# A change to a kernel

A Trainium2 kernel in Tile. Each change is traced through the code before it is run; then its result is given, and at the end why.

## The inputs

From the reference program:

~~~python
D_MODEL = 1024
BATCH = 1
SEQ = 256
DEPTH = 2
D_MIX = D_MODEL
GLA_HEADS = 4
GLA_DK = 64
GLA_DV = 128
GLA_QK = GLA_HEADS * GLA_DK
GLA_WIDTH = GLA_HEADS * GLA_DV
GLA_LOWRANK = 16
GLA_TAU = 16.0
GLA_CHUNK = 64
SSD_HEADS = 8
SSD_HEADDIM = 64
SSD_WIDTH = SSD_HEADS * SSD_HEADDIM
SSD_GROUPS = 2
SSD_STATE = 64
SSD_BC = SSD_GROUPS * SSD_STATE
SSD_CONV = 4
SSD_CONV_DIM = SSD_WIDTH + 2 * SSD_BC
SSD_CHUNK = 128
D_FF = 3584
N_EXPERTS = 8
TOP_K = 2
EPS = 1e-6
IN_SIZES = (GLA_QK, GLA_QK, GLA_WIDTH, GLA_WIDTH, GLA_LOWRANK,
            SSD_WIDTH, SSD_WIDTH, SSD_BC, SSD_BC, SSD_HEADS)
IN_SPLITS = [int(s) for s in np.cumsum(IN_SIZES)[:-1]]
D_IN_PROJ = int(sum(IN_SIZES))
kernel_name = "hybrid_gla_ssd_adaln_moe_trunk"
~~~

The reference program's inputs, by name, type and shape:

~~~text
x: float32 [1, 256, 1024]
c: float32 [1, 1024]
ada_w: float32 [2, 1024, 6144]
ada_b: float32 [2, 6144]
norm1_w: float32 [2, 1024]
w_in: float32 [2, 1024, 2840]
gla_a_w: float32 [2, 16, 256]
gla_a_b: float32 [2, 256]
gla_norm_w: float32 [2, 128]
conv_w: float32 [2, 4, 768]
conv_b: float32 [2, 768]
dt_bias: float32 [2, 8]
a_log: float32 [2, 8]
d_skip: float32 [2, 8]
ssd_norm_w: float32 [2, 512]
w_out: float32 [2, 1024, 1024]
norm2_w: float32 [2, 1024]
ffn_w_gate: float32 [1, 1024, 3584]
ffn_w_up: float32 [1, 1024, 3584]
ffn_w_down: float32 [1, 3584, 1024]
router_w: float32 [1, 1024, 8]
moe_w_gate: float32 [1, 8, 1024, 3584]
moe_w_up: float32 [1, 8, 1024, 3584]
moe_w_down: float32 [1, 8, 3584, 1024]
final_norm_w: float32 [1024]
~~~

## The kernel

This version passes the check below. Parts that the changes do not touch are left out, as marked.

~~~python
from collections import deque
from contextlib import ExitStack
import concourse.bass as bass
import concourse.tile as tile
from concourse import mybir
from concourse._compat import with_exitstack
F = mybir.dt.float32
R = mybir.dt.float32r
BF = mybir.dt.bfloat16
I32 = mybir.dt.int32
U32 = mybir.dt.uint32
AF = mybir.ActivationFunctionType
OP = mybir.AluOpType
AX = mybir.AxisListType
P = 128
D = 1024
DK = D // P
NL = 2
FF = 3584
FC = 512
NFC = FF // FC
# ... lines 22 to 28 stand in the diff
@with_exitstack
def trunk(ctx: ExitStack, tc: tile.TileContext, a: dict, out: bass.AP):
    nc = tc.nc
    pe, dve, act, pool, sp = nc.tensor, nc.vector, nc.scalar, nc.gpsimd, nc.sync
    const = ctx.enter_context(tc.tile_pool(name="const", bufs=1))
    wpool = ctx.enter_context(tc.tile_pool(name="wpool", bufs=NH))
    main = ctx.enter_context(tc.tile_pool(name="main", bufs=1))
    psum = ctx.enter_context(tc.tile_pool(name="psum", bufs=1, space=bass.MemoryType.PSUM))
    ctx.enter_context(tc.manual_schedule())
    uid = [0]
    def nm(s):
        uid[0] += 1
        return f"{s}_{uid[0]}"
    def ps_mm():
        return psum.tile([P, 512], F, name=nm("mm"), tag="mm", bufs=3)
    def ps_t():
        return psum.tile([P, 512], F, name=nm("pt"), tag="t", bufs=1)
    turn = [0]
    def ps_y(tag):
        return psum.tile([P, 512], F, name=nm("y"), tag=f"y{tag}", bufs=2)
    def ps_pair():
        turn[0] ^= 1
        return [ps_y(turn[0]), ps_y(turn[0])]
# ... lines 52 to 66 stand in the diff
            if kind == "bar":
                continue
            if kind == "ada":
                l, j, k = what
                view = a["ada_w"][l, k * 256:(k + 1) * 256, j * D:(j + 1) * D].rearrange("(k p) n -> p k n", p=P)
            elif kind == "adah":
                l, j, hf, k = what
                c0 = j * D + hf * 512
# ... lines 75 to 85 stand in the diff
            raws[i] = r
            n += 1
    def split_half(r, shape, i):
        n = shape[0] // 2
        src = r[:, i * n:(i + 1) * n]
        h = wpool.tile([P, n] + shape[1:], R, name=nm("wh"), tag="wh", bufs=NH)
        act.activation(h, src, AF.Copy)
        lo = wpool.tile([P, n] + shape[1:], R, name=nm("wl"), tag="wl", bufs=NH)
        dve.tensor_tensor(lo, src, h.bitcast(F), op=OP.subtract)
        return i * n, n, h, lo
    def fill(limit=99):
        while limit and state["out"] < NH and state["next"] < len(plan):
            i = state["next"]
            kind, what, shape = plan[i]
            if kind == "bar":
                return
            r = raws[i]
            if kind == "w":
                if state["part"] is None:
                    ready.append(split_half(r, shape, 0))
                    state["part"] = 1
                    state["out"] += 1
                    limit -= 1
                    continue
                ready.append(split_half(r, shape, 1))
                state["part"] = None
                state["out"] += 1
                limit -= 1
            elif kind == "ada":
# ... lines 115 to 117 left out
            state["next"] += 1
            del raws[i]
            pump()
    def pass_bar():
        assert plan[state["next"]][0] == "bar"
        state["next"] += 1
        pump()
# ... lines 125 to 127 left out
    def w_done(n=1):
        state["out"] -= n
        if later:
            later.popleft()()
        if not state["hold"]:
            fill()
    first = main.tile([P, 512], F, name="first", tag="rt", bufs=2)
    prow, brow, c_rows, jp = first[:102, 0:P], first[:96, P:256], first[:DK, 256:384], first[:, 384:512].bitcast(I32)
    sp.dma_start(c_rows, a["c"].rearrange("b (k p) -> (b k) p", p=P))
    x = main.tile([P, 2, D], F, name="x")
# ... lines 138 to 149 left out
    rw = const.tile([P, DK, NE], F, name="rw")
    sw = const.tile([P, NL, DK, 24], F, name="sw")
# ... lines 152 to 161 left out
    for i, name in enumerate(("dt_bias", "a_log", "d_skip")):
        pool.dma_start(dtb[:, i], dram(a[name], 0, [[0, P], [8, NL], [1, 8]]))
# ... lines 164 to 166 left out
    s_col = const.tile([P, DK], F, name="s_col")
    negA = const.tile([P, NL, 8], F, name="negA")
    pcol = const.tile([P, 102], F, name="pcol")
    bcol = const.tile([P, 2, 6, DK], F, name="bcol")
    mods = const.tile([P, NL, 6, DK], F, name="mods")
    msum = const.tile([P, NL, 6, DK], F, name="msum")
    pt = ps_t()
    pe.transpose(pt[:, :DK], c_rows, ident[:DK, :DK])
    act.activation(s_col, pt[:, :DK], AF.Silu)
    tri = const.tile([P, P], F, name="tri")
    dve.tensor_scalar(tri, jp, 0.0, None, op0=OP.is_ge)
    btri = const.tile([P, P], F, name="btri")
    dve.tensor_scalar(btri, jp, 0.0, 1.0 / 16.0, op0=OP.is_ge, op1=OP.mult)
    dve.memset(btri[0:64, 64:128], 0.0)
    bmask = btri.bitcast(I32)
    def pc(base, l, per, k):
        i = base + l * per + k
        return pcol[:, i:i + 1]
    def make_cols():
        p = ps_t()
        pe.transpose(p[:, :102], prow, ident[:102, :102])
        pe.transpose(p[:, 128:224], brow, ident[:96, :96])
# ... lines 189 to 194 stand in the diff
        else:
            dve.scalar_tensor_tensor(acc, w, s_col[:, k:k + 1], acc, op0=OP.mult, op1=OP.add)
    def ada_cols(l, j, hf):
        ks = slice(4 * hf, 4 * hf + 4)
        p = ps_t()
        for k in range(4):
            pe.transpose(p[:, k * P:(k + 1) * P], wide[l, j][:, hf, k * P:(k + 1) * P], ident)
        junk = main.tile([P, 512], F, name=nm("rt"), tag="rt", bufs=2)
        for k in range(4):
            act.activation(junk[:, k * P:(k + 1) * P], p[:, k * P:(k + 1) * P], AF.Copy,
                           accum_out=msum[:, l, j, 4 * hf + k:4 * hf + k + 1])
        dve.tensor_tensor(mods[:, l, j, ks], msum[:, l, j, ks], bcol[:, l, j, ks], op=OP.add)
    def ada_half_sum(l, j, hf, i, r):
        if j:
            if i == 0:
                wide[l, j, hf] = ps_y(0)
            acc = wide[l, j, hf][:1]
            for kk in range(4):
                k = 4 * i + kk
# ... lines 214 to 220 stand in the diff
        ks = slice(4 * hf, 4 * hf + 4)
        row = main.tile([P, 512], F, name=nm("rt"), tag="rt", bufs=2)
        act.activation(row[0:1], wide[l, 1, hf][:1], AF.Copy)
        p = ps_y(0)
        for k in range(4):
            pe.transpose(p[:, 256 + k:257 + k], row[0:1, k * P:(k + 1) * P], ident[:1, :1])
        dve.tensor_tensor(mods[:, l, 1, ks], p[:, 256:260], bcol[:, l, 1, ks], op=OP.add)
        p = ps_t()
        for k in range(4):
            pe.transpose(p[:, k * P:(k + 1) * P], wide[l, 0][:, hf, k * P:(k + 1) * P], ident)
        dve.tensor_reduce(msum[:, l, 0, ks], p.rearrange("p (k n) -> p k n", k=4), axis=AX.X, op=OP.add)
        dve.tensor_tensor(mods[:, l, 0, ks], msum[:, l, 0, ks], bcol[:, l, 0, ks], op=OP.add)
# ... lines 233 to 239 stand in the diff
        if i == 3:
            sums.append(6 * l + j)
            later.extend([lambda: None] * 4)
            later.append(lambda: ada_cols(l, j, 0))
            later.append(lambda: (ada_cols(l, j, 1), sums.popleft()))
    def ada_need(l, j):
        while sums and sums[0] <= 6 * l + j:
            later.popleft()()
    def mm3(ps, xh, xl, wh, wl, start, stop):
        pe.matmul(ps, xh, wh, start=start, stop=False)
        pe.matmul(ps, xl, wh, start=False, stop=False)
        pe.matmul(ps, xh, wl, start=False, stop=stop)
    def row_bcast(col):
        row = main.tile([P, D], F, name=nm("row"), tag="row", bufs=1)
        for hf in range(2):
# ... lines 255 to 261 left out
    def rstd(ss, n, width):
        r = main.tile([P, n], F, name=nm("rs"), tag="rs", bufs=4)
# ... lines 264 to 266 left out
    def row_stats(t):
        work = main.tile([P, 640], F, name=nm("xn"), tag="xn", bufs=2)
        ss = main.tile([P, 2], F, name=nm("ss"), tag="ss", bufs=2)
        def sq(hf):
            act.activation(work[:, P:], x[:, t, hf * 512:(hf + 1) * 512], AF.Square, accum_out=ss[:, hf:hf + 1])
        def finish():
            r = main.tile([P, 1], F, name=nm("rs"), tag="rs", bufs=4)
            dve.tensor_scalar(r, ss[:, 0:1], 1.0 / D, EPS, op0=OP.mult, op1=OP.add)
            dve.scalar_tensor_tensor(r, ss[:, 1:2], 1.0 / D, r, op0=OP.mult, op1=OP.add)
# ... lines 276 to 281 left out
    def residual(y, row, t, hf):
        hs = slice(hf * 512, (hf + 1) * 512)
        tmp = main.tile([P, 512], F, name=nm("rt"), tag="rt", bufs=2)
        dve.tensor_tensor(tmp, y[hf], row[:, hs], op=OP.mult)
        dve.tensor_tensor(x[:, t, hs], x[:, t, hs], tmp, op=OP.add)
    def scaled(eng, tmp, src, scale, shift):
        for k in range(len(scale)):
            if eng is act and shift is None:
                act.activation(tmp[:, k], src[:, k], AF.Copy, scale=scale[k])
            elif eng is act:
                act.activation(tmp[:, k], src[:, k], AF.Identity, scale=scale[k], bias=shift[k])
            elif shift is None:
# ... lines 294 to 296 left out
    def split_tmp(src, scale):
        return main.tile([P, len(scale), src.shape[-1]], F, name=nm("sct"), tag="rt", bufs=2)
# ... lines 299 to 302 left out
        dve.tensor_tensor(dst_l, tmp, dst_h.bitcast(F), op=OP.subtract)
# ... lines 304 to 312 left out
    def new_hT():
        h = main.tile([P, DK, 256], R, name=nm("hTh"), tag="hTh")
        lo = main.tile([P, DK, 256], R, name=nm("hTl"), tag="hTl")
        return h, lo
    def norm_cols(l, base, jsc, hf):
        am = main.tile([P, 4], F, name=nm("amh"), tag="amh", bufs=2)
# ... lines 319 to 337 left out
    def down_part(ys, t, xT, part, first, last, hfs=(0, 1)):
        k, wh, wl = part
        for hf in hfs:
            hs = slice(hf * 512, (hf + 1) * 512)
            mm3(ys[t][hf], xT[0][:, k, halves_of(t)], xT[1][:, k, halves_of(t)], wh[:, 0, hs], wl[:, 0, hs],
                first, last)
    def last_parts(k0s):
        parts = []
        for k0 in k0s:
            for _ in range(2):
                k, n, wh, wl = w_next()
                parts.append((k0 + k, wh, wl))
        return parts
    def handoff(ys, row, xT, k0s, norm, t0_work):
        l, base, jsc, jsh = norm
        parts = last_parts(k0s)
        state["hold"] = True
        sq0, fin0, diag0 = row_stats(0)
        sq1, fin1, diag1 = row_stats(1)
        for hf in range(2):
            for i, part in enumerate(parts):
                down_part(ys, 0, xT, part, False, i == 3, (hf,))
# ... lines 360 to 362 left out
        for i, part in enumerate(parts):
            down_part(ys, 1, xT, part, False, i == 3, (0,))
        residual(ys[1], row, 1, 0)
        sq1(0)
        for i, part in enumerate(parts):
            down_part(ys, 1, xT, part, False, i == 3, (1,))
# ... lines 369 to 373 left out
            if i == 0:
                while later:
# ... lines 376 to 387 left out
        state["hold"] = False
        pvs = []
        t0_work(hT, lambda: pvs.extend(norm_T(1, hf, dg1, q) for hf, q in enumerate(ps_pair())))
        norm_split(pvs, hT, 1, ams, sh)
        return hT
    am = const.tile([P, DK], F, name="am")
    rwa = const.tile([P, DK, NE], F, name="rwa")
    cst = const.tile([P, NE], F, name="cst")
    def router_consts():
        dve.scalar_tensor_tensor(am, mods[:, 1, 4], 1.0, pcol[:, 24:32], op0=OP.add, op1=OP.mult)
        dve.tensor_tensor(rwa, rw, am[:, :, None].to_broadcast([P, DK, NE]), op=OP.mult)
        p = ps_t()
        for k in range(DK):
            pe.matmul(p[:, :NE], mods[:, 1, 3, k:k + 1].to_broadcast([P, P]), rw[:, k], start=k == 0, stop=k == 7)
        dve.tensor_copy(cst, p[:, :NE])
    def wview(l, c0, c1, k0, k1):
        return a["w_in"][l, k0 * P:k1 * P, c0:c1].rearrange("(k p) n -> p k n", p=P)
    def tok_part(ps, hT, t, part, base=0):
        k0, n, wh, wl = part
# ... lines 407 to 411 left out
    def col_part(pss, hT, part, base=0, shared=False):
        k0, n, wh, wl = part
# ... lines 414 to 419 left out
    def first_t0(pss, held):
        def go(hT, mid):
            pss.extend([ps_mm(), ps_mm()])
            for i in range(4):
                if i == 3:
                    mid()
                part = w_next()
                held.append(part)
                tok_part(pss[0], hT, 0, part, 4 * (i // 2))
        return go
    def first_rest(pss, held, hT):
        for i, part in enumerate(held):
            tok_part(pss[1], hT, 1, part, 4 * (i // 2))
            w_done()
    def mixer(l, mp, hT, pz, held):
        swh = mp.tile([P, DK, 24], R, name=nm("swh"), tag="swh")
        swl = mp.tile([P, DK, 24], R, name=nm("swl"), tag="swl")
# ... lines 437 to 443 left out
        if l == 0:
            hT = new_hT()
            for i in range(2):
                pv = []
                for ps in (ps_mm, ps_t if i else ps_mm):
# ... lines 449 to 455 left out
                    pv.append(p)
                am = norm_cols(0, 0, 1, i)
                args = []
                for j in range(2):
                    k0 = 4 * i + 2 * j
                    args.append((hT[0][:, k0:k0 + 2], hT[1][:, k0:k0 + 2], pv[j],
# ... lines 462 to 464 left out
                if i == 0:
                    pz.extend([ps_mm(), ps_mm()])
                pass_bar()
                for _ in range(2):
                    part = w_next()
                    for t in range(2):
                        tok_part(pz[t], hT, t, part, 4 * i)
# ... lines 472 to 475 left out
                    small_split()
                    shared_part(px, 0)
        else:
            small_split()
            first_rest(pz, held, hT)
            px = ps_pair()
        psw = ps_t()
        for k in range(DK):
            mm3(psw[:24, :256], swh[:, k], swl[:, k], hT[0][:, k], hT[1][:, k], k == 0, k == 7)
        alrT = mp.tile([25, 256], F, name=nm("alrT"), tag="gm", bufs=1)
        pool.memset(alrT, 1.0)
        sz = mp.tile([P, 2, 512], F, name=nm("sz"), tag="sz")
# ... lines 488 to 496 stand in the diff
        att = []
        for t in range(2):
            z_t = mp.tile([P, 4, P], F, name=nm("attm"), tag=f"attm{t}")
            pool.memset(z_t, 0.0)
            att.append(z_t)
        ktt = mp.tile([P, 3, 256], F, name=nm("ktt"), tag="ktt")
        pool.memset(ktt, 0.0)
        s_pad = []
        for c in range(3):
            z_t = mp.tile([P, 4, P], F, name=nm("spad"), tag=f"spad{c}")
            pool.memset(z_t, 0.0)
            s_pad.append(z_t)
        s_ssd = mp.tile([P, 512], F, name=nm("sssd"), tag="sssd")
        pool.memset(s_ssd, 0.0)
        if l:
            shared_part(px, 0)
            shared_part(px, 0)
        shared_part(px, 4)
        p = ps_t()
        for t in range(2):
            pe.transpose(p[:, t * 32:t * 32 + 24], alrT[0:24, halves_of(t)], ident[:24, :24])
        dtt = mp.tile([P, 2, 8], F, name=nm("dtt"), tag="dtt")
        dve.tensor_tensor(dtt, p[:, :64].rearrange("p (t n) -> p t n", t=2)[:, :, 16:24],
                          dtb[:, 0, l][:, None, :].to_broadcast([P, 2, 8]), op=OP.add)
# ... lines 521 to 527 stand in the diff
                return pcol[:, cw + l * 24 + j * 6 + ct:cw + l * 24 + j * 6 + ct + 1]
            act.activation(xc[:, ct], xin[:, ct, 0:256], AF.Identity, scale=w_(0), bias=pc(cb, l, 6, ct))
            for j in range(1, 4):
                dve.scalar_tensor_tensor(xc[:, ct], xin[:, ct, j:j + 256], w_(j), xc[:, ct], op0=OP.mult, op1=OP.add)
        pbc = ps_pair()[0]
        for i in range(2):
            conv(2 * i)
            conv(2 * i + 1)
            shared_part([pbc], 0)
        act.activation(xin[:, 4:6, 3:259], pbc.rearrange("p (c t) -> p c t", c=2), AF.Copy)
        pq = ps_pair()
        shared_part(pq, 0)
        conv(4)
# ... lines 541 to 543 left out
        act.activation(xc[:, 0:4], xc[:, 0:4], AF.Silu)
        act.activation(xc[:, 4:6], xc[:, 4:6], AF.Silu)
        bTp = mp.tile([P, 2, 256], F, name=nm("bTp"), tag="a2", bufs=3)
        pool.memset(bTp, 0.0)
        for g in range(2):
            pool.tensor_copy(bTp[g * 64:(g + 1) * 64, g, :], xc[g * 64:(g + 1) * 64, 4, :])
        shared_part(pq, 4)
        pl = ps_t()
        for t in range(2):
            pe.matmul(pl[:, t * 256:(t + 1) * 256], alrT[:, halves_of(t)], gaw[:, l], start=True, stop=True)
        lfd = mp.tile([P, 528], F, name=nm("la"), tag="la")
        la = lfd[:, :512].rearrange("p (t d) -> p t d", t=2)
        lf, dta = lfd[:, :512], lfd[:, 512:528].rearrange("p (t h) -> p t h", t=2)
        if l == 0:
            act.activation(negA, dtb[:, 1], AF.Exp)
            dve.tensor_scalar(negA, negA, -1.0, None, op0=OP.mult)
        act.activation(dta, dtt, AF.Abs)
        act.activation(lf, pl, AF.Abs)
        act.activation(lfd, lfd, AF.Exp, scale=-1.0)
        act.activation(lfd, lfd, AF.Ln, bias=ones[:, 0:1])
# ... lines 564 to 574 stand in the diff
                pe.transpose(p[:, ct * P:(ct + 1) * P], xc[:, ct, halves_of(t)], ident)
            act.activation(xtok[:, t], p, AF.Copy)
            dve.tensor_tensor(xdt[:, t].rearrange(h8, h=8), p.rearrange(h8, h=8),
                              dtt[:, t, :, None].to_broadcast([P, 8, 64]), op=OP.mult)
        def v_part(ps, base):
            part = w_next()
            for t in range(2):
                tok_part(ps[t], hT, t, part, base)
            w_done()
        ees = []
        def decay(t, pcb):
# ... lines 586 to 596 stand in the diff
                    dve.tensor_tensor(dec[:, hs], pcb[i][:, :, 127], cum[:, 0, hs], op=OP.subtract)
                act.activation(dec, dec, AF.Exp)
        def masked(t):
            gm = mp.tile([P, 2, P], F, name=nm("gm"), tag="gm", bufs=1)
            dve.tensor_tensor(gm, pGv[:, t], tri[:, None, :].to_broadcast([P, 2, P]), op=OP.mult)
            eev = ees[t].rearrange("p (g h) i -> p g h i", g=2)
            for g in range(2):
                dve.tensor_tensor(eev[:, g], eev[:, g], gm[:, g, None, :].to_broadcast([P, 4, P]), op=OP.mult)
        pv = [ps_mm(), ps_mm()]
        dec = mp.tile([P, 8], F, name=nm("dec"), tag="dec")
        xp = ps_pair()
        v_part(pv, 0)
        x_tok(0, xp[0])
        v_part(pv, 0)
        pb = ps_mm()
        pbv = pb.rearrange("p (d t) -> p d t", d=2)
        for dt_ in range(2):
            for t in range(2):
                pe.matmul(pbv[:, dt_, halves_of(t)], la[:, t, halves_of(dt_)], btri, start=True, stop=True)
        pcum = ps_t()
        pe.matmul(pcum[:, :16], tri, dta.rearrange("p t h -> p (t h)"), start=True, stop=True)
        x_tok(1, xp[1])
        blast = mp.tile([P, 2, 4], F, name=nm("bl"), tag="bl")
# ... lines 620 to 626 stand in the diff
        qe = mp.tile([P, 2, 256], F, name=nm("qe"), tag="qe")
        dve.scalar_tensor_tensor(qe, qkT[:, 0:2], 0.125, eb, op0=OP.mult, op1=OP.mult)
        for b in range(2):
            ps_ = slice(b * 64, (b + 1) * 64)
            dve.tensor_tensor(kep[ps_, b::2, :], qkT[ps_, 2:4], enb[ps_], op=OP.mult)
        for c in range(1, 4):
            o = (c % 2) * 64
            pool.tensor_copy(qep[:, :, c - 1, o:o + 64], qe[:, :, c * 64:(c + 1) * 64])
        ap_ = ps_pair()
        ktl = mp.tile([P, 2, 256], F, name=nm("ktl"), tag="a2", bufs=3)
        for dt_ in range(2):
            for c in range(3):
# ... lines 639 to 642 left out
        dve.tensor_tensor(ktl[:, :, :192], ktl[:, :, :192], qkT[:, 2:4, :192], op=OP.mult)
        v_part(pv, 4)
        for t in range(2):
            p = ap_[t]
            for h in range(4):
                pe.matmul(p[:, h * P:(h + 1) * P], kep[:, h, halves_of(t)], qe[:, h // 2, halves_of(t)],
                          start=True, stop=True)
            dve.copy_predicated(att[t], bmask[:, None, :].to_broadcast([P, 4, P]),
                                p.rearrange("p (h i) -> p h i", h=4))
        decay(0, ps_pair())
        pG = ps_mm()
        pGv = pG.rearrange("p (t g i) -> p t g i", t=2, g=2)
        for t in range(2):
            for g in range(2):
                pe.matmul(pGv[:, t, g], bTp[:, g, halves_of(t)], xc[:, 5, halves_of(t)], start=True, stop=True)
        v_part(pv, 4)
        v = mp.tile([P, 2, 512], F, name=nm("v"), tag="v")
# ... lines 660 to 666 stand in the diff
                          v[:, c // 2, dt_ * 256:(dt_ + 1) * 256], start=True, stop=True)
            for dt_ in range(2):
                for b in range(2):
                    ps_ = slice(b * 64, (b + 1) * 64)
                    src = p[ps_, dt_ * 256 + b * P:dt_ * 256 + (b + 1) * P]
                    dst = s_pad[c][ps_, 2 * dt_ + b, :]
                    if c == 0:
                        dve.tensor_copy(dst, src)
                    else:
                        dve.scalar_tensor_tensor(dst, s_pad[c - 1][ps_, 2 * dt_ + b, :],
                                                 eb[ps_, dt_, c * 64 + 63:c * 64 + 64], src,
                                                 op0=OP.mult, op1=OP.add)
        def gla_out(t, po):
# ... lines 680 to 686 left out
            junk = main.tile([P, 4, P], F, name=nm("rt"), tag="rt", bufs=2)
# ... lines 688 to 690 left out
            dve.tensor_tensor(mg[:, t, 0:512].rearrange(h8, h=4), pov, r[:, :, None].to_broadcast([P, 4, P]),
                              op=OP.mult)
        yts = []
        def ssd_y(t, p):
            for h in range(8):
                pe.matmul(p[:, h * 64:(h + 1) * 64], ees[t][:, h], xdt[:, t, h * 64:(h + 1) * 64],
                          start=True, stop=True)
            yt = mp.tile([P, 512], F, name=nm("yt"), tag="a2", bufs=3)
            dve.tensor_tensor(yt.rearrange(h8, h=8), xtok[:, t].rearrange(h8, h=8),
                              dtb[:, 2, l, :, None].to_broadcast([P, 8, 64]), op=OP.mult)
            dve.tensor_tensor(yt, p, yt, op=OP.add)
            yts.append(yt)
        def ssd_norm(t):
# ... lines 704 to 706 left out
            act.activation(mg[:, t, 512:1024], yt, AF.Square, accum_out=ss)
            r = rstd(ss, 1, 512.0)
            dve.tensor_scalar(mg[:, t, 512:1024], yt, r, None, op0=OP.mult)
# ... lines 710 to 721 left out
        pe.transpose(p[:, :P], xc[:, 4, 0:P], ident)
# ... lines 723 to 725 left out
        dve.tensor_tensor(xdl.rearrange(h8, h=8), xdt[:, 0].rearrange(h8, h=8),
                          dec[:, :, None].to_broadcast([P, 8, 64]), op=OP.mult)
        y2 = ps_pair() + ps_pair()
        contrib(0, y2[0])
        v_part(pg, 0)
        pst = ps_t()
        pe.matmul(pst, btok, xdl, start=True, stop=True)
        for g in range(2):
            ps_ = slice(g * 64, (g + 1) * 64)
            act.activation(s_ssd[ps_, g * 256:(g + 1) * 256], pst[ps_, g * 256:(g + 1) * 256], AF.Copy)
        ssd_y(0, y2[1])
        masked(1)
        ssd_norm(0)
# ... lines 739 to 744 stand in the diff
        dve.tensor_tensor(yi.rearrange(h8, h=8), pyi.rearrange(h8, h=8),
                          ecum[:, 1, :, None].to_broadcast([P, 8, 64]), op=OP.mult)
        dve.tensor_tensor(yts[1], yts[1], yi, op=OP.add)
# ... lines 748 to 753 stand in the diff
            act.activation(sg[:, t], pg[t], AF.Silu)
        mT = new_hT()
        def merged_T(t, k0):
            ts_ = halves_of(t)
            cols = [pc(34, l, 4, k) if k0 else pc(32, l, 1, 0) for k in range(4)]
            split_cols(mT[0][:, k0:k0 + 4, ts_], mT[1][:, k0:k0 + 4, ts_], transpose4(mg[:, t], k0 // 4, ps_mm()), cols)
        merged_T(0, 4)
        if l:
            router_consts()
        gla_out(1, y2[0])
        merged_T(1, 4)
        for t in range(2):
            dve.tensor_tensor(mg[:, t, 0:512], mg[:, t, 0:512], sg[:, t], op=OP.mult)
        py = [ps_pair(), ps_pair()]
# ... lines 768 to 793 left out
    def tok_product(hT, nt):
        pss = [ps_mm() for _ in range(nt)]
        for i in range(4):
            part = w_next()
            for t in range(nt):
                tok_part(pss[t], hT, t, part, 4 * (i // 2))
# ... lines 800 to 816 left out
        pg, held = first
# ... lines 818 to 836 left out
    def expert(fp, hT, y, at=None):
        pend = None
        at = at or (lambda c, pos: None)
        for c in range(NFC):
            s = silu(fp, tok_product(hT, 1))
            at(c, "g")
            if pend is not None:
# ... lines 844 to 848 left out
            def mid():
                last.append(new_th(fp, P))
                transp(s[:, 0], last[0], 0)
            if pend is not None:
# ... lines 853 to 855 left out
        for hf in range(2):
            for _ in range(2):
# ... lines 858 to 862 left out
    def glu_items(wg, wu, wd, nt, each=None):
        def down(c):
            for i in range(2):
                f0 = c * FC + i * 256
                w_item(wd[f0:f0 + 256, :].rearrange("(k p) n -> p k n", p=P), [2, D])
# ... lines 868 to 870 left out
            for w in (wg, wu):
                for i in range(2):
                    w_item(w[i * 512:(i + 1) * 512, c * FC:(c + 1) * FC].rearrange("(k p) n -> p k n", p=P), [4, FC])
                    if each:
                        each()
            if c:
                down(c - 1)
        if nt == 2:
            down(NFC - 1)
        else:
            for hf in range(2):
                w_item(wd[(NFC - 1) * FC:, hf * 512:(hf + 1) * 512].rearrange("(k p) n -> p k n", p=P), [4, 512])
# ... lines 883 to 890 stand in the diff
        ix = mo.tile([P, 2, 8], U32, name="ix")
        ixf = mo.tile([P, 2, 8], F, name="ixf")
        oh = mo.tile([P, 2, 2, 8], F, name="oh")
        pr = mo.tile([P, 2, 2], F, name="pr")
        mr = mo.tile([P, 2, 8], F, name="mr")
        mb = mo.tile([P, 2, 8], BF, name="mb")
        gates = mo.tile([P, 2, 8], F, name="gates")
        pos = mo.tile([P, 2, 8], F, name="pos")
        cnt = mo.tile([P, 8], F, name="cnt")
        cmx = mo.tile([P, 1], F, name="cmx")
        cmi = mo.tile([P, 1], I32, name="cmi")
        shc = mods[:, l, 3]
        strib = mo.tile([P, P], BF, name="strib")
        pool.tensor_tensor(strib, tri, ident, op=OP.subtract)
        onesb = mo.tile([P, P], BF, name="onesb")
# ... lines 906 to 913 stand in the diff
            act.activation(xT[:, ks, halves_of(t)], pv, AF.Copy)
        def logits(t, p, hf):
            for kk in range(4 * hf, 4 * hf + 4):
                pe.matmul(p[:NE, :P], rwa[:, kk], xT[:, kk, halves_of(t)], start=kk == 0, stop=kk == 7)
        def choose(t, p, r):
            dve.tensor_copy(lgT[:, halves_of(t)], p[:NE, :P])
            pe.transpose(p[:, 256:264], lgT[:, halves_of(t)], ident[:NE, :NE])
            dve.scalar_tensor_tensor(lg[:, t], p[:, 256:264], r, cst, op0=OP.mult, op1=OP.add)
            dve.max(mx[:, t], lg[:, t])
            dve.max_index(ix[:, t], mx[:, t], lg[:, t])
            dve.tensor_copy(ixf[:, t], ix[:, t])
            dve.tensor_tensor(oh[:, t], iota_s[:, None, :8].to_broadcast([P, 2, 8]),
# ... lines 926 to 928 left out
        state["hold"] = True
        sq0, fin0, _ = row_stats(0)
        sq1, fin1, _ = row_stats(1)
        for hf in range(2):
            for i, part in enumerate(parts):
                down_part(ys, 0, mT, part, False, i == 3, (hf,))
# ... lines 935 to 937 left out
        for i, part in enumerate(parts):
            down_part(ys, 1, mT, part, False, i == 3, (0,))
# ... lines 940 to 942 left out
        for i, part in enumerate(parts):
            down_part(ys, 1, mT, part, False, i == 3, (1,))
# ... lines 945 to 947 left out
            if i == 1:
                stat_T(0, 0, ps_t())
                stat_T(0, 1, ps_mm())
        residual(ys[1], row, 1, 1)
        sq1(1)
        tp = ps_pair()
        stat_T(1, 0, tp[0])
        for hf in range(2):
            logits(0, pl[0], hf)
        stat_T(1, 1, tp[1])
        choose(0, pl[0], r0)
        r1 = fin1()
# ... lines 960 to 965 stand in the diff
        pe.matmul(pp[:, 8:16], onesb, mb[:, 0], start=False, stop=True)
        pe.matmul(pp[:, 16:24], onesb, mb[:, 0], start=True, stop=False)
        pe.matmul(pp[:, 16:24], onesb, mb[:, 1], start=False, stop=True)
        for t, r in enumerate((r0, r1)):
            dve.tensor_scalar(mr[:, t], mb[:, t], r, None, op0=OP.mult)
        dve.tensor_copy(pos, pp[:, 0:16].rearrange("p (t e) -> p t e", t=2))
        fill(1)
        def make_gates():
            dve.tensor_copy(cnt, pp[:, 16:24])
            dve.tensor_reduce(cmx, cnt, axis=AX.X, op=OP.max)
            dve.tensor_scalar(cmi, cmx, float(-P), 0.0, op0=OP.add, op1=OP.max)
            for t in range(2):
# ... lines 978 to 985 left out
        xgh = main.tile([P, 2, DK, P], R, name="xgh", tag="hTh")
        xgl = main.tile([P, 2, DK, P], R, name="xgl", tag="hTl")
        def slots(e, base):
            pm = mo.tile([P, 2, P], F, name=nm("pm"), tag="pm", bufs=2)
            if base:
                sl = mo.tile([P, 2], F, name=nm("sl"), tag="sl", bufs=2)
# ... lines 992 to 996 left out
        def gather(pm, hf, ps, eng=act):
            p = ps()
            hs = slice(hf * 512, (hf + 1) * 512)
            for t in range(2):
                pe.matmul(p, pm[:, t], x[:, t, hs], start=t == 0, stop=t == 1)
            xs = mo.tile([P, 512], F, name=nm("xs"), tag="xs", bufs=2)
            if eng is act:
# ... lines 1004 to 1012 left out
        def slots_T(pm, ps=ps_t):
            pT = mo.tile([P, 2, P], R, name=nm("pT"), tag="pT", bufs=2)
# ... lines 1015 to 1019 left out
        def y_split(y, hf, row=None):
            yh = mo.tile([P, 512], R, name=nm("yh"), tag="yh", bufs=2)
            yl = mo.tile([P, 512], R, name=nm("yl"), tag="yl", bufs=2)
            src = y[hf]
            if row is not None:
                src = main.tile([P, 512], F, name=nm("rt"), tag="rt", bufs=2)
# ... lines 1026 to 1029 left out
        def combine(e, pT, yhl, hf, first, dst, ps=ps_mm):
            hs = slice(hf * 512, (hf + 1) * 512)
            for t in range(2):
# ... lines 1033 to 1035 left out
                g = gates[:, t, e:e + 1]
                if first:
                    dve.tensor_scalar(dst[:, t, hs], p, g, None, op0=OP.mult)
                else:
                    dve.scalar_tensor_tensor(dst[:, t, hs], p, g, dst[:, t, hs], op0=OP.mult, op1=OP.add)
        def finisher():
            ss = mo.tile([P, 2, 2], F, name=nm("fss"), tag="fss")
            xf = mo.tile([P, 2, D], F, name=nm("xf"), tag="acc")
            def sq(hf):
                for t in range(2):
                    junk = main.tile([P, 512], F, name=nm("rt"), tag="rt", bufs=2)
                    act.activation(junk, xo[:, t, hf * 512:(hf + 1) * 512], AF.Square, accum_out=ss[:, t, hf:hf + 1])
# ... lines 1048 to 1054 stand in the diff
                    r = mo.tile([P, 1], F, name=nm("fr"), tag="fr", bufs=2)
                    dve.tensor_scalar(r, ss[:, t, 0:1], 1.0 / D, EPS, op0=OP.mult, op1=OP.add)
                    dve.scalar_tensor_tensor(r, ss[:, t, 1:2], 1.0 / D, r, op0=OP.mult, op1=OP.add)
                    pool.tensor_tensor(r, r, mhalf[:, 0:1], op=OP.pow)
                    rs.append(r)
                weigh(1)
                for t in range(2):
                    if t:
                        act.activation(xf[:, t], xf[:, t], AF.Copy, scale=rs[t])
                    else:
                        dve.tensor_scalar(xf[:, t], xf[:, t], rs[t], None, op0=OP.mult)
                    (act if t else sp).dma_start(out[0, t * P:(t + 1) * P, :], xf[:, t])
# ... lines 1067 to 1073 left out
        state["hold"] = False
# ... lines 1075 to 1077 left out
        for e in range(NE):
# ... lines 1079 to 1081 left out
            final = e == NE - 1
            def free():
                return ps_y(other)
            def at(c, where):
# ... lines 1086 to 1090 left out
                if prev is not None:
# ... lines 1092 to 1094 left out
                    if (c, where) == (0, "u"):
                        combine(pe_, ppT, y0, 0, pe_ == 0, acc, free)
                    if (c, where) == (1, "g"):
                        combine(pe_, ppT, nxt["y1"], 1, pe_ == 0, acc, free)
# ... lines 1099 to 1102 left out
                        nxt["pm"] = slots(e + 1, 0)
                    if (c, where) == (4, "u"):
                        nxt["xs"] = [gather(nxt["pm"], hf, free) for hf in range(2)]
                    if (c, where) == (5, "g"):
                        nxt["pT"] = slots_T(nxt["pm"], free)
                    if (c, where) == (5, "u"):
                        gather_T(e + 1, nxt["xs"][0], 0, free)
                    if (c, where) == (6, "g"):
                        gather_T(e + 1, nxt["xs"][1], 1, free)
                elif (c, where) in ((2, "g"), (3, "g")):
                    t = c - 2
                    for hf in range(2):
# ... lines 1115 to 1122 stand in the diff
        sq, weigh, write = finisher()
        y1 = y_split(y, 1, g2)
        combine(NE - 1, prev[1], prev[3], 0, False, xo)
        sq(0)
        combine(NE - 1, prev[1], y1, 1, False, xo)
        sq(1)
        weigh(0)
        write()
        wg, wu, wd = a["moe_w_gate"][0], a["moe_w_up"][0], a["moe_w_down"][0]
        over = nc.values_load(cmi[0:1, 0:1], min_val=0, max_val=P)
        with tc.If(over > 0):
            for e in range(NE):
# ... lines 1135 to 1139 left out
                first_item = len(plan)
                glu_items(wg[e], wu[e], wd[e], 1)
                assert state["next"] == first_item
                pump()
                fill()
                expert(mo, (xgh[:, e % 2], xgl[:, e % 2]), y)
                for hf in range(2):
                    combine(e, pT, y_split(y, hf, g2), hf, False, xo)
# ... lines 1148 to 1156 left out
    def mixer_items(l):
        def w(c0, c1, i):
            w_item(wview(l, c0, c1, 4 * i, 4 * i + 4), [4, 512])
        def more(n=1):
            for _ in range(n if l == 0 else 0):
                ada_next()
        z, xs_, q, v, g = (1552, 2064), (2064, 2576), (0, 512), (512, 1024), (1024, 1536)
        if l == 0:
            for i in range(2):
                for j in (1, 0):
                    plan.append(("adah", (0, j, 0, i), [4, 512]))
            plan.append(("bar", None, None))
            for i in range(2):
                plan.append(("adah", (0, 1, 1, i), [4, 512]))
            w(*z, 0)
            w(*xs_, 0)
            for i in range(2):
                plan.append(("adah", (0, 0, 1, i), [4, 512]))
            plan.append(("bar", None, None))
# ... lines 1176 to 1186 left out
                more(ns[i])
        for k0, n in ((4, 3), (6, 2), (0, 0), (2, 0)):
            w_item(a["w_out"][l, k0 * P:(k0 + 2) * P, :].rearrange("(k p) n -> p k n", p=P), [2, D])
            more(n)
        if l == 0:
            assert ada_rest[0] == (0, 5, 0), ada_rest[0]
    mixer_items(0)
    cnt_ = [0]
    def each():
        if cnt_[0] % 6 < 4:
            ada_next()
        cnt_[0] += 1
# ... lines 1199 to 1205 stand in the diff
    dgs = []
    for t in range(2):
        sq, fin, diag = row_stats(t)
        sq(0)
        sq(1)
        dgs.append(diag(fin()))
    fill()
    make_cols()
    with tc.tile_pool(name="mix0", bufs=1) as mp:
        py, g1, mT = mixer(0, mp, None, [], [])
    with tc.tile_pool(name="ffn", bufs=1) as fp:
        pss, held = [], []
        hT = handoff(py, g1, mT, (0, 2), (0, 16, 4, 3), first_t0(pss, held))
        ys = [ps_pair(), ps_pair()]
        g2 = [None]
        def at(c):
            if c == NFC - 1:
                g2[0] = row_bcast(mods[:, 0, 5])
# ... lines 1224 to 1229 stand in the diff
        py, g1, mT = mixer(1, mp, hT, pz, held)
    with tc.tile_pool(name="moe", bufs=1) as mo:
        moe(mo, py, g1, mT)
_INS = ["x", "c", "ada_w", "ada_b", "norm1_w", "w_in", "gla_a_w", "gla_a_b", "gla_norm_w", "conv_w", "conv_b",
        "dt_bias", "a_log", "d_skip", "ssd_norm_w", "w_out", "norm2_w", "ffn_w_gate", "ffn_w_up", "ffn_w_down",
        "router_w", "moe_w_gate", "moe_w_up", "moe_w_down", "final_norm_w"]
def kernel(**inputs):
    import numpy as np
    import concourse.bacc as bacc
    from concourse.bass_utils import run_bass_kernel_spmd
    nc = bacc.Bacc("TRN2", target_bir_lowering=False, num_devices=1)
    arrays, aps = {}, {}
    for name in _INS:
        v = np.ascontiguousarray(inputs[name])
        arrays["in_" + name] = v
        aps[name] = nc.dram_tensor("in_" + name, v.shape, mybir.dt.from_np(v.dtype), kind="ExternalInput").ap()
    o = nc.dram_tensor("out_0", (1, 256, D), F, kind="ExternalOutput").ap()
# ... lines 1247 to 1250 left out
~~~

## The check

Each version is built for the chip and then run in the instruction-level simulator with its race detector on. The run must end, and the outputs must be finite and agree with the reference within bounds. A version can fail by a data race, a semaphore race, a deadlock, NaN or inf, wrong values, a read of memory that it has not written, or a refusal by the build. The simulator fills memory that was never written with NaN and refuses most reads of bytes that still belong to an earlier tile. Tile gives a tile its slot at its first write; tiles of one tag take their slots in the order in which the code first writes them, while other ready work may be reordered; a deadlock over slots is found when the kernel is built.

## Change 1, to the kernel above

~~~diff
--- before.py
+++ after.py
@@ -22,7 +22,6 @@
 NE = 8
 EPS = 1e-6
 RAW = 6
-RAW_MOE = 2
 NH = 4
 def dram(ap, offset, dims):
     return bass.AP(tensor=ap.tensor, offset=ap.offset + offset, ap=dims)
@@ -52,15 +51,21 @@
     def halves_of(t):
         return slice(t * P, (t + 1) * P)
     plan = []
-    state = {"dma": 0, "next": 0, "part": None, "out": 0, "hold": False, "mo": None, "moe": 0}
+    state = {"dma": 0, "next": 0, "part": None, "out": 0, "hold": False}
+    extra, taken = [], {}
     raws, ready, later, sums = {}, deque(), deque(), deque()
     def w_item(view, shape):
         plan.append(("w", view, shape))
     def ada_item(l, j, i):
         plan.append(("ada", (l, j, i), [2, D]))
+    def big(tag, shape, dt=F):
+        return main.tile([P] + shape, dt, name=nm(tag), tag=tag)
+    def lend(*tags):
+        extra.extend(tags)
+        pump()
     def pump():
         n = sum(1 for i in raws if i >= state["next"])
-        while n < RAW + (RAW_MOE if state["mo"] else 0) and state["dma"] < len(plan):
+        while n < RAW + len(extra) and state["dma"] < len(plan):
             i = state["dma"]
             kind, what, shape = plan[i]
             state["dma"] += 1
@@ -75,11 +80,12 @@
                 view = a["ada_w"][l, k * 512:(k + 1) * 512, c0:c0 + 512].rearrange("(k p) n -> p k n", p=P)
             else:
                 view = what
-            n_moe = i - state["moe"]
-            if state["mo"] and n_moe >= RAW and n_moe % (RAW + RAW_MOE) >= RAW:
-                r = state["mo"].tile([P] + shape, F, name=nm("raw"), tag="raw", bufs=RAW_MOE)
+            if sum(1 for k in raws if taken.get(k) is None) < RAW:
+                taken[i] = None
+                r = wpool.tile([P] + shape, F, name=nm("raw"), tag="raw", bufs=RAW)
             else:
-                r = wpool.tile([P] + shape, F, name=nm("raw"), tag="raw", bufs=RAW)
+                taken[i] = next(g for g in extra if g not in [taken[k] for k in raws])
+                r = big(taken[i], shape)
             if i == 2:
                 small_loads()
             sp.dma_start(r, view)
@@ -189,6 +195,11 @@
         act.activation(pcol, p[:, :102], AF.Copy)
         act.activation(bcol.rearrange("p l j k -> p (l j k)"), p[:, 128:224], AF.Copy)
     wide = {}
+    accs = big("ada", [2, 2, 512])
+    n_acc = [0]
+    def ada_acc():
+        n_acc[0] ^= 1
+        return accs[:, n_acc[0]]
     def mult_add(acc, w, k):
         if k == 0:
             dve.tensor_scalar(acc, w, s_col[:, k:k + 1], None, op0=OP.mult)
@@ -214,7 +225,7 @@
                 pe.matmul(acc, s_col[:, k:k + 1], r[:, kk], start=k == 0, stop=k == 7)
         else:
             if (hf, i) == (0, 0):
-                wide[l, j] = main.tile([P, 2, 512], F, name=nm("acch"), tag="adaacc", bufs=2)
+                wide[l, j] = ada_acc()
             for kk in range(4):
                 mult_add(wide[l, j][:, hf], r[:, kk], 4 * i + kk)
     def ada_half_cols(l, hf):
@@ -233,7 +244,7 @@
     def ada_sum(l, j, i, r):
         if i == 0:
             ada_need(l, j - 2)
-            wide[l, j] = main.tile([P, 2, 512], F, name=nm("acc"), tag="adaacc", bufs=2)
+            wide[l, j] = ada_acc()
         acc = wide[l, j].rearrange("p h n -> p (h n)")
         for kk in range(2):
             mult_add(acc, r[:, kk], 2 * i + kk)
@@ -488,9 +499,10 @@
         for t in range(2):
             act.activation(sz[:, t], pz[t], AF.Silu)
         dve.tensor_copy(alrT[0:24, :], psw[:24, :256])
-        xin = mp.tile([P, 6, 259], F, name=nm("xin"), tag="xm", bufs=1)
+        xin = big("xm", [2048])[:, :6 * 259].rearrange("p (c t) -> p c t", c=6)
         pool.memset(xin[:, :, 0:3], 0.0)
-        kep = mp.tile([P, 4, 256], F, name=nm("kep"), tag="q4", bufs=2)
+        kq = big("q4", [2, 4, 256])
+        kep, qkT = kq[:, 0], kq[:, 1]
         pool.memset(kep, 0.0)
         qep = mp.tile([P, 2, 3, P], F, name=nm("qep"), tag="qep")
         pool.memset(qep, 0.0)
@@ -521,7 +533,8 @@
         shared_part(px, 4)
         for j in range(2):
             act.activation(xin[:, 2 * j:2 * j + 2, 3:259], px[j].rearrange("p (c t) -> p c t", c=2), AF.Copy)
-        xc = mp.tile([P, 6, 256], F, name=nm("xc"), tag="xc")
+        xce = big("xce", [8, 256])
+        xc, eb = xce[:, 0:6], xce[:, 6:8]
         cb, cw = 42, 54
         def conv(ct):
             def w_(j):
@@ -564,11 +577,10 @@
         dve.scalar_tensor_tensor(lf, pl, 0.0, lf, op0=OP.min, op1=OP.subtract)
         dve.scalar_tensor_tensor(dtt, dtt, 0.0, dta, op0=OP.max, op1=OP.add)
         dve.tensor_tensor(dta, dtt, negA[:, l][:, None, :].to_broadcast([P, 2, 8]), op=OP.mult)
-        qkT = mp.tile([P, 4, 256], F, name=nm("qkT"), tag="q4", bufs=2)
         for j in range(2):
             act.activation(qkT[:, 2 * j:2 * j + 2].rearrange("p c t -> p (c t)"), pq[j], AF.Copy)
-        xtok = mp.tile([P, 2, 512], F, name=nm("xtok"), tag="xtok")
-        xdt = mp.tile([P, 2, 512], F, name=nm("xdt"), tag="xdt")
+        xx = big("xx", [4, 512])
+        xtok, xdt = xx[:, 0:2], xx[:, 2:4]
         h8 = "p (h d) -> p h d"
         def x_tok(t, p):
             for ct in range(4):
@@ -586,11 +598,13 @@
             pcb = [q.rearrange("p (h i) -> p h i", h=4) for q in pcb]
             for h in range(8):
                 pe.matmul(pcb[h // 4][:, h % 4], dta[:, t, h:h + 1].to_broadcast([P, P]), tri, start=True, stop=True)
-            ee = mp.tile([P, 8, P], F, name=nm("ee"), tag="q4", bufs=2)
+            if t == 0:
+                both = big("q4", [2, 8, P])
+                ees.extend((both[:, 0], both[:, 1]))
+            ee = ees[t]
             for h in range(8):
                 act.activation(ee[:, h], pcb[h // 4][:, h % 4], AF.Relu, scale=-1.0, bias=cum[:, t, h:h + 1])
             act.activation(ee, ee, AF.Exp, scale=-1.0)
-            ees.append(ee)
             if t == 0:
                 for i in range(2):
                     hs = slice(4 * i, 4 * i + 4)
@@ -620,7 +634,6 @@
         dve.tensor_copy(blast, pbv[:, :, 63::64])
         cum = mp.tile([P, 2, 8], F, name=nm("cum"), tag="cum")
         dve.tensor_copy(cum, pcum[:, :16].rearrange("p (t h) -> p t h", t=2))
-        eb = mp.tile([P, 2, 256], F, name=nm("eb"), tag="eb")
         act.activation(eb, pbv, AF.Exp)
         enb = mp.tile([P, 2, 256], F, name=nm("enb"), tag="a2", bufs=3)
         act.activation(enb, pbv, AF.Exp, scale=-1.0)
@@ -660,7 +673,7 @@
         for t in range(2):
             act.activation(v[:, t], pv[t], AF.Copy)
         pg = [ps_mm(), ps_mm()]
-        mg = mp.tile([P, 2, D], F, name=nm("mg"), tag="xm", bufs=1)
+        mg = big("xm", [2, D])
         def contrib(c, p):
             for dt_ in range(2):
                 pe.matmul(p[:, dt_ * 256:(dt_ + 1) * 256], ktt[:, c, halves_of(dt_)],
@@ -739,6 +752,8 @@
         v_part(pg, 4)
         contrib(1, y2[0])
         ssd_y(1, y2[2])
+        if l:
+            lend("xx", "q4")
         pyi = ps_mm()
         pe.matmul(pyi, xc[:, 5, halves_of(1)], s_ssd, start=True, stop=True)
         yi = mp.tile([P, 512], F, name=nm("yi"), tag="a2", bufs=3)
@@ -748,6 +763,8 @@
         ssd_norm(1)
         v_part(pg, 4)
         contrib(2, y2[3])
+        if l:
+            lend("xce")
         gla_out(0, y2[1])
         sg = mp.tile([P, 2, 512], F, name=nm("sg"), tag="sg")
         for t in range(2):
@@ -883,8 +900,6 @@
     def moe(mo, ys, row, mT):
         l = 1
         acc = mo.tile([P, 2, D], F, name="acc", tag="acc")
-        fnw = mo.tile([P, D], F, name="fnw")
-        pool.dma_start(fnw, dram(a["final_norm_w"], 0, [[0, P], [1, D]]))
         lgT = mo.tile([NE, 256], F, name="lgT")
         lg = mo.tile([P, 2, 8], F, name="lg")
         mx = mo.tile([P, 2, 8], F, name="mx")
@@ -906,8 +921,7 @@
         pool.memset(onesb, 1.0)
         iota_s = mo.tile([P, P], F, name="iota_s")
         pool.iota(iota_s, pattern=[[1, P]], base=0, channel_multiplier=0, allow_small_or_imprecise_dtypes=True)
-        state["mo"] = mo
-        xT = mo.tile([P, DK, 256], F, name="xT", tag="xT")
+        xT = big("xm", [DK, 256])
         def stat_T(t, hf, p):
             pv = transpose4(x[:, t], hf, p)
             ks = slice(4 * hf, 4 * hf + 4)
@@ -960,6 +974,10 @@
         for hf in range(2):
             logits(1, pl[1], hf)
         choose(1, pl[1], r1)
+        lend("xm")
+        fnw = [main.tile([P, 512], F, name=nm("fnw"), tag="xn", bufs=2) for _ in range(2)]
+        for hf in range(2):
+            pool.dma_start(fnw[hf], dram(a["final_norm_w"], hf * 512, [[0, P], [1, 512]]))
         pp = ps_mm()
         pe.matmul(pp[:, 0:8], strib, mb[:, 0], start=True, stop=True)
         pe.matmul(pp[:, 8:16], strib, mb[:, 1], start=True, stop=False)
@@ -1048,7 +1066,7 @@
             def weigh(hf):
                 hs = slice(hf * 512, (hf + 1) * 512)
                 for t in range(2):
-                    dve.tensor_tensor(xf[:, t, hs], xo[:, t, hs], fnw[:, hs], op=OP.mult)
+                    dve.tensor_tensor(xf[:, t, hs], xo[:, t, hs], fnw[hf], op=OP.mult)
             def write():
                 rs = []
                 for t in range(2):
@@ -1115,8 +1133,10 @@
                         hs = slice(hf * 512, (hf + 1) * 512)
                         dve.tensor_tensor(acc[:, t, hs], acc[:, t, hs], g2[:, hs], op=OP.mult)
                         dve.tensor_tensor(xo[:, t, hs], x[:, t, hs], acc[:, t, hs], op=OP.add)
+            if e == NE - 2:
+                extra.remove("xm")
             if final:
-                xo = mo.tile([P, 2, D], F, name="xo", tag="xT")
+                xo = big("xm", [2, D])
             expert(mo, (xgh[:, e % 2], xgl[:, e % 2]), y, at=at)
             prev = (e, pT, y, nxt["y0"])
             pT = nxt.get("pT")
@@ -1199,7 +1219,6 @@
     glu_items(a["ffn_w_gate"][0], a["ffn_w_up"][0], a["ffn_w_down"][0], 2, each)
     assert not ada_rest, len(ada_rest)
     mixer_items(1)
-    state["moe"] = len(plan)
     for e in range(NE):
         glu_items(a["moe_w_gate"][0, e], a["moe_w_up"][0, e], a["moe_w_down"][0, e], 1)
     pump()
@@ -1224,6 +1243,7 @@
         ths = dense(fp, hT, ys, (pss, held), at)
         while later:
             later.popleft()()
+        lend("ada")
         pz, held = [], []
         hT = handoff(ys, g2[0], ths, (0, 2), (1, 0, 1, 0), first_t0(pz, held))
     with tc.tile_pool(name="mix1", bufs=1) as mp:
~~~

### Trace

1. The hunks, in order.
- a. `RAW_MOE` goes.
- b. `state` loses "mo" and "moe". New: `extra`, `taken`, `big` (a `main` tile, bufs 1), `lend`. The limit in `pump` becomes `RAW + len(extra)`.
- c. A raw weight tile is tag "raw" while fewer than 6 live raws hold it, else a free lent tag.
- d. `accs`, tag "ada", [P,2,2,512]; `ada_acc` alternates halves, used at two sites in place of "adaacc".
- e. `xin` moves to `main` "xm"; `kep` and `qkT` share one "q4" tile.
- f. `xc` and `eb` share "xce".
- g. `xtok` and `xdt` share "xx".
- h. Both `ees` share a second "q4" tile made in `decay(0)`.
- i. `mg` takes "xm".
- j. Layer 1: `lend("xx", "q4")`, `lend("xce")`.
- k. `fnw` becomes two "xn" tiles; `xT` takes "xm"; `lend("xm")`.
- l. `extra.remove("xm")` at e = 6; `xo` takes "xm".
- m. `lend("ada")` before the second `handoff`.

2. Space. Each big tag is 8192 B a partition, the size of a raw ([2,1024] or [4,512] fp32). `main` gains xm, q4, xce, xx: 32 KiB; "ada" replaces "adaacc" at 8 KiB. The mix pools lose xm 8, q4 8, xc 6, eb 2, xtok 4, xdt 4: 32 KiB. The moe pool loses fnw 4, xT 8, raw 16: 28 KiB, a net growth of 4 KiB. The ffn phase grows by 32 KiB. Its tiles (`silu`, `new_th`) stand in omitted lines, so the total cannot be formed; space stays open.

3. Allocation in `pump`. Does `next(...)` run dry? With `n < RAW + len(extra)` and 6 raws on "raw", fewer than `len(extra)` raws hold lent tags, so one is free. After `extra.remove("xm")` the length is 4. With 6 on raw, n < 10 means at most 3 on lent tags, so one of ada, xx, q4, xce is free. `taken[k]` exists for every key in `raws`, since it is set before `raws[i] = r`.

4. Slot order. Items are consumed in plan order and `del raws[i]` follows the second `split_half`. A new "raw" tile is made only with at most 5 live, and a lent tag is reused only after its item left `raws`. Each new DMA therefore waits on readers that are already traced. A slot cycle needs a reader traced after the DMA, which steps 5 to 9 test tag by tag.

5. "ada". `n_acc` starts 0, so the halves run 1, 0, 1. The first is `wide[0,0]` from `ada_half_sum`; j = 1 uses PSUM. Is a half overwritten before its readers are traced? `ada_sum` calls `ada_need(l, j - 2)` at `i == 0`, which drains `later` until every sum up to `6*l + j - 2` has left `sums`; its `ada_cols` are then traced. For (1,0) the bound is 4, the holder two back. The half of (0,0) is next taken by (0,3), after one more sum, that of (0,2); `ada_half_cols` precedes the bars that gate those items, with its call in omitted lines. The `k == 0` branch overwrites with `tensor_scalar`, so no stale sum is added. Is every ada item consumed before `lend("ada")`? `assert not ada_rest` puts all inside the dense items. Twelve or more `each` sites a chunk do not matter; the last chunk's `down` items follow every ada item, and `fill` has passed them once `dense` leaves the last parts to `handoff`. `while later` then traces the remaining `ada_cols`. A correction on certainty: `handoff` still takes four halves of `down(6)`, and those stand after all ada items of chunk 6, while `down(5)` also follows them and is consumed in `dense`. That closes it.

6. "q4" in the mixer. `kq` is first written by `pool.memset(kep, 0.0)`, and `qkT` by the ACT copies from `pq`. Readers: `qe`, `kep` products, `ktl` times `qkT[:, 2:4, :192]`, and the `ap_` matmuls on `kep`. All are traced before `decay(0, ps_pair())`, where `both` is first written. Before the change `ee0` and `ee1` took the two slots of `kep` and `qkT`; now `both` waits on both. The wait is on the readers just listed, which stand earlier in the trace and depend on nothing in `decay`. `decay(1)` writes `both[:, 1]` before `masked(1)`; its call is omitted. The last reader is `ssd_y(1, y2[2])`, the line above `lend("xx", "q4")`.

7. "xx". `x_tok` writes `xtok[:, t]` and `xdt[:, t]` whole for t = 0, 1. The readers are `xdl` and `ssd_y(0)`, `ssd_y(1)`, all before the lend. `ssd_norm(1)` uses `yt`, `sz` and `mg`. No printed line names `xtok` or `xdt` later.

8. "xce". `xc` is [6,256], `eb` [2,256], disjoint. `xc` is last read by `pyi`'s matmul on `xc[:, 5, halves_of(1)]`. `eb` is last read in `contrib(2, y2[3])` as the pointer `eb[ps_, dt_, 191:192]`. `lend("xce")` follows both. The printed part of `gla_out` does not name `eb`; `qe` and `qep` already carry it. Lines 680 to 686 are left out. The `eb` view keeps fp32, the partition in dim 0, and offset 6144 B.

9. "xm". The chain is xin, mg, xin, mg, xT, raws, xo. `xin` uses 1554 of 2048 columns and is written in 0:3 and 3:259 for all six channels; `conv` reads 0:259. `mg` is last read in `merged_T`, inside the mixer. `xT` is last read in `logits(1, pl[1], hf)`, before `lend("xm")`. Is a raw still on "xm" when `xo` is first written? The removal comes before `expert(6)`. At most 11 raws are outstanding then, and an expert has 7 × 6 = 42 items, so that raw is consumed early in expert 6. `xo` is first written at (2,"g") of expert 7, so the slot is free. Inside `tc.If`, `pump` uses raw, ada, xx, q4 and xce, whose earlier tiles are all finished; "xm" stays with `xo`.

10. `fnw` on "xn", bufs 2. The holders are the two `work` tiles of `row_stats` in `moe`, whose `diag` is discarded as `_`. `sq1(1)` and `fin1()` are traced before the DMAs. Both halves are written whole, [P,512] from offsets 0 and 512, fp32 to fp32, with only the source repeating. `weigh(hf)` reads `fnw[hf]` against `xo[:, t, hs]`, both from partition 0. A later "xn" tile would cycle with the reads inside the `If`; `finisher` uses "rt", and no printed line takes "xn" again. For their slots the Pool DMAs wait only on ACT squares traced earlier.

11. SP queue. A lent DMA waits on the release of the lent tile and holds back later loads. The releasing instructions are traced before the lend and need only weights whose DMAs were issued earlier, so the wait ends.

12. Weighing. No printed line gives a certain fault. Every lend follows the last printed reader of its tag, and Tile orders the reuse. Open risks, in order of meeting: no space at build from 32 KiB more in the ffn phase, then an omitted reader of a lent tile giving a slot deadlock. The riskiest new access is the weight DMA into "xce", closed by `lend("xce")` standing after `contrib(2, y2[3])`. The forecast is a pass.

Verdict before the run: it passes the check (chance of passing: 72 in 100).

### Result

The version passed the check.

## Why change 1 passed

A near version deadlocked:

~~~text
DeadlockException: Deadlock detected!
Tile q4_149_922 (needed by I-982, InstActivation from kernel.py::605) is waiting for a slot of tag 'q4' of pool 'main' (bufs=1); all of that tag's slots are held by q4_148_921.
Tile raw_175_1051 (needed by I-1052, InstDMACopy from kernel.py::91) is waiting for a slot of tag 'raw' of pool 'wpool' (bufs=6); all of that tag's slots are held by raw_131_836, raw_142_891, raw_143_895, raw_153_956, raw_161_1005, raw_162_1009.
If the tiles on a line above must be live at the same time, raise bufs= for their tag or give some of them another tag.
  line 1266, in kernel: with tile.TileContext(nc) as tc:
~~~

From that version to this one:

~~~diff
--- before.py
+++ after.py
@@ -600,5 +600,6 @@
                 pe.matmul(pcb[h // 4][:, h % 4], dta[:, t, h:h + 1].to_broadcast([P, P]), tri, start=True, stop=True)
             if t == 0:
-                ees.extend(big("q4", [2, 8, P])[:, i] for i in range(2))
+                both = big("q4", [2, 8, P])
+                ees.extend((both[:, 0], both[:, 1]))
             ee = ees[t]
             for h in range(8):
~~~

The tightest place is tag "q4". Before the change each `ee` was its own tile with `bufs=2`. `big` gives the tag one slot, yet both decay matrices must be live together: `masked(1)` directly follows `ssd_y(0, y2[1])`, so `decay(1)` is traced before the last read of `ees[0]`. The line `both = big("q4", [2, 8, P])` makes one 8192 B tile, and `ees` holds its two halves, so one slot suffices.

The near version put `big(...)` inside a generator over `range(2)`, which calls it twice and makes two tiles. The message names them: `q4_149_922`, needed by the activation I-982 (line 605 of that version is the `Relu`, and the first write of `ees[1]` comes in `decay(1)`), waits for the only slot, held by `q4_148_921`. That tile is released only after `ssd_y(0)`, which likely stands behind work that needs the blocked ACT stream; the message does not name that link. The line on "raw" is likely a consequence: `split_half` needs ACT, so the six raws are never released and I-1052 waits.

The deciding rule comes from the message: tiles of one tag that must be live together need that many slots. The deadlock was found while building, so no program existed. The open doubt about space in the ffn phase is settled by the build; behaviour on a chip is not run.

The trace in hindsight. Step 6 decided it by treating `both` as one tile, written after all readers of `kq`; it never asked whether one slot holds both `ees`, and step 12 ranked "xce" riskiest instead.

Step 5 is false twice. "Twelve or more `each` sites a chunk": the printed loop has 2 × 2 = 4. "Puts all inside the dense items": `more` also places ada items in `mixer_items(0)`. Its claim that `down(5)` follows every ada item rested on left-out lines; 28 remaining items at 4 per 6 calls need 40 calls and the printed loop gives 7 × 4 = 28, so `down` likely calls `each` too. Calls 39 and 40 then fall in `down(5)` and place the last two ada items there, so that claim is likely false as well.

Steps 2, 6, 8 and 9 also leaned on left-out lines. The pass settles ffn space and late readers of lent tags.

To carry over. When tiles of a tag with several slots are merged into one tile of a single-slot tag, count how often the allocating call is evaluated, generators included. Then check that no two tiles of that tag must be live at once.
